# A change to a kernel

A Trainium2 kernel in raw Bass. Each change is traced through the code before it is run; then its result is given, and at the end why.

## The inputs

From the reference program:

~~~python
D_MODEL = 1024
BATCH = 1
SEQ = 256
DEPTH = 1
RMS_EPS = 1e-6
NEG_BIG = -1e30
TINY = 1e-20
HG_HEADS = 4
HG_DK = 128
HG_DV = 128
HG_CHUNK = 64
MOBA_HEADS = 4
MOBA_DH = 128
MOBA_BLOCK = 256
MOBA_TOPK = 3
MOBA_Q_CHUNK = 32
DSA_HEADS = 4
DSA_DH = 128
DSA_KV_RANK = 256
IDX_HEADS = 8
IDX_DIM = 64
DSA_TOPK_MAX = 256
DSA_Q_BLOCK = 128
REL_BUCKETS = 32
REL_MAX_DIST = 2048
N_BRANCH = 3
D_FF = ((8 * D_MODEL // 3 + 255) // 256) * 256
HG_W = HG_HEADS * HG_DV
MOBA_W = MOBA_HEADS * MOBA_DH
DSA_W = DSA_HEADS * DSA_DH
IN_SIZES = (HG_HEADS * HG_DK, HG_HEADS * HG_DK, HG_W, HG_W,
            MOBA_W, MOBA_W, MOBA_W,
            DSA_W, DSA_KV_RANK,
            IDX_HEADS * IDX_DIM, IDX_DIM, IDX_HEADS,
            N_BRANCH * D_MODEL)
IN_WIDTH = sum(IN_SIZES)
kernel_name = 'hybrid_hgrn2_moba_dsa_gated_block'
_drawn_inputs = setup_inputs
def setup_inputs(seed: int = 0) -> dict:
    key = jax.random.key(seed)
    ks = jax.random.split(key, 24)
    f32 = jnp.float32
    def nrm(k, shape, scale):
        return jax.random.normal(k, shape, f32) * scale
    def gain(k, shape):
        return 1.0 + 0.05 * jax.random.normal(k, shape, f32)
    return {
        'x': nrm(ks[0], (BATCH, SEQ, D_MODEL), 1.0),
        'w_in': nrm(ks[1], (DEPTH, D_MODEL, IN_WIDTH), D_MODEL ** -0.5),
        'pre_mix_norm': gain(ks[2], (DEPTH, D_MODEL)),
        'post_mix_norm': gain(ks[3], (DEPTH, D_MODEL)),
        'pre_ffn_norm': gain(ks[4], (DEPTH, D_MODEL)),
        'post_ffn_norm': gain(ks[5], (DEPTH, D_MODEL)),
        'hg_lb_logits': nrm(ks[6], (DEPTH, HG_HEADS * HG_DK), 0.5),
        'hg_norm_w': gain(ks[7], (DEPTH, HG_DV)),
        'dsa_kv_norm': gain(ks[8], (DEPTH, DSA_KV_RANK)),
        'dsa_w_uk': nrm(ks[9], (DEPTH, DSA_KV_RANK, DSA_HEADS, DSA_DH), DSA_KV_RANK ** -0.5),
        'dsa_w_uv': nrm(ks[10], (DEPTH, DSA_KV_RANK, DSA_HEADS, DSA_DH), DSA_KV_RANK ** -0.5),
        'idx_k_norm_w': gain(ks[11], (DEPTH, IDX_DIM)),
        'idx_k_norm_b': nrm(ks[12], (DEPTH, IDX_DIM), 0.02),
        'rel_bias': nrm(ks[13], (REL_BUCKETS, MOBA_HEADS + DSA_HEADS), 0.5),
        'w_branch_a': nrm(ks[14], (DEPTH, HG_W, D_MODEL), HG_W ** -0.5),
        'w_branch_b': nrm(ks[15], (DEPTH, MOBA_W, D_MODEL), MOBA_W ** -0.5),
        'w_branch_c': nrm(ks[16], (DEPTH, DSA_W, D_MODEL), DSA_W ** -0.5),
        'w_out': nrm(ks[17], (DEPTH, D_MODEL, D_MODEL), D_MODEL ** -0.5),
        'w_ffn_in': nrm(ks[18], (DEPTH, D_MODEL, 2 * D_FF), D_MODEL ** -0.5),
        'w_ffn_out': nrm(ks[19], (DEPTH, D_FF, D_MODEL), D_FF ** -0.5),
    }
def setup_inputs(seed=0):
    import zlib
    import numpy as np
    out = dict(_drawn_inputs(seed))
    spreads = {}
    factors = {'dsa_kv_norm': 2.813, 'hg_norm_w': 3.543}
    for name, (base, spread) in spreads.items():
        noise = np.random.default_rng([zlib.crc32(name.encode()), seed]).standard_normal(out[name].shape)
        drawn = base * np.exp(spread * noise) if base else spread * noise
        out[name] = __import__('jax').numpy.asarray(drawn.astype(out[name].dtype))
    for name, factor in factors.items():
        out[name] = (out[name] * factor).astype(out[name].dtype)
    return out
~~~

## The kernel

This version passes the check below. Parts that the changes do not touch are left out, as marked.

~~~python
from contextlib import ExitStack
import concourse.bass as bass
import numpy as np
from concourse import mybir
F32 = mybir.dt.float32
F32R = mybir.dt.float32r
U8 = mybir.dt.uint8
ALU = mybir.AluOpType
ACT = mybir.ActivationFunctionType
AX = mybir.AxisListType
P = 128
D = 1024
S = 256
TT = S // P
KT = D // P
H = 4
HW = H * P
# ... lines 18 to 27 left out
BUCKETS, TW, SKEW = 32, 384, 16
# ... lines 29 to 46 left out
BLOCKS = plan_blocks()
BLOCK = {n: b for b, (n, _, _) in enumerate(BLOCKS)}
def plan_units():
    units = []
    for b, (name, n, w) in enumerate(BLOCKS):
        if name == "out0":
            units += [(b + c, kt + k, w) for kt in (0, n // 2) for c in range(2) for k in range(0, n // 2, 2)]
        elif name != "out1":
            units += [(b, kt, w) for kt in range(0, n, 2)]
        if name == "dq":
            units += [(BLOCK["uk"], 0, HW), (BLOCK["uv"], 0, HW)]
    return units[:-2]
UNITS = plan_units()
OFFSETS = [int(v) for v in np.cumsum([0] + [P * 2 * w for _, _, w in UNITS])]
LAST_UNIT = {BLOCKS[b][0]: u for u, (b, _, _) in enumerate(UNITS)}
# ... lines 62 to 67 stand in the diff
NSTRIP = P // STRIP
IN_STRIP = [w for w in LEVELS if 2 * w <= STRIP]
HALF_STRIP = STRIP // 2
N_MASKS = len(IN_STRIP) * HALF_STRIP
JOBS = (["hT00", "hT10", "hT01", "hT11", "rel", "ckvT", "iqT0", "iqT1", "kc0", "kc1", "vc0", "vc1", "ikT"]
        + [f"ix{i}" for i in range(6)] + ["dqT0", "dqT1", "hfT0", "hfT1", "hqT0", "hqT1",
                                          "diag", "L1", "dl0", "dl1", "dl2", "L2", "L4", "L8", "mqT0", "mqT1", "L16",
# ... lines 75 to 81 left out
def bias_runs():
    n = np.arange(S)
    half = BUCKETS // 2
    nf = np.maximum(n, half).astype(np.float32)
    large = half + (np.log(nf / half) / np.log(2048 / half) * (BUCKETS - half)).astype(np.int32)
    return np.where(n < half, n, np.minimum(large, BUCKETS - 1))
def constants():
# ... lines 89 to 92 left out
    hot = np.zeros((BUCKETS + 1, TW), np.float32)
    bucket = bias_runs()
    for m in range(TW):
        dist = S - 1 - m
        hot[bucket[dist] if dist >= 0 else BUCKETS, m] = 1.0
    return eye, np.ascontiguousarray(strips), hot
COLS = {"pre_mix": (0, 8), "lb": (8, 12), "kv_norm": (12, 14), "ik_w": (14, 15), "ik_b": (15, 16)}
NCOLS = 16
def build_block(nc, w_stream, x_in, cols_in, eye_in, levels_in, hot_in, rel_in,
                hg_norm, post_mix, pre_ffn, post_ffn, out):
    ctx = ExitStack()
    with ctx:
        def sb(name, shape, dt=F32, stack=ctx):
            return stack.enter_context(nc.sbuf_tensor(name, shape, dt))
        def sem(name):
            return ctx.enter_context(nc.semaphore(name))
        ring = ExitStack()
        raw = sb("raw", [P, RING, 1024], stack=ring)
        ring.close()
        wl = sb("wl", [P, RING, 1024], F32R)
        wh = sb("wh", [P, SPLIT, 1024], F32R)
        hTh = sb("hTh", [P, KT, S], F32R)
        hTl = sb("hTl", [P, KT, S], F32R)
        eye = sb("eye", [P, P])
        cols = sb("cols", [P, NCOLS])
# ... lines 118 to 121 left out
        yh = [sb(f"yh{b}", [P, H, S], F32R) for b in range(3)]
        yl = [sb(f"yl{b}", [P, H, S], F32R) for b in range(3)]
# ... lines 124 to 129 left out
        ckvT = sb("ckvT", [P, RT, S], stack=early)
        ikT = sb("ikT", [P, S], stack=early)
        ckvh, ckvl = yh[0][:, 0:RT], yl[0][:, 0:RT]
        hqT = sb("hqT", [P, H, S], stack=early)
        iqT = hqT
        kT = sb("kT", [P, H, S], stack=early)
        pre = sb("pre", [P, H, S], stack=early)
        qp = sb("qp", [P, H, S], stack=early)
        near = sb("near", [P, H * TT, STRIP], stack=early)
        tri = sb("tri", [P, H, TW], stack=early)
        qT = sb("qT", [P, H, S], stack=early)
        kcT = sb("kcT", [P, H, S], stack=early)
# ... lines 142 to 145 left out
        bias = sb("bias", [P, 2 * H, S], stack=early)
        prob = sb("prob", [P, H * TW], stack=early)
        probT = sb("probT", [P, H * TW], stack=early)
        rel = sb("rel", [BUCKETS + 1, 2 * H], stack=early)
# ... lines 150 to 153 left out
        hot = work[0:BUCKETS + 1]
# ... lines 155 to 166 left out
        mTh = sb("mTh", [P, KT, S], F32R, stack=merging)
        mTl = sb("mTl", [P, KT, S], F32R, stack=merging)
        merged = sb("merged", [P, TT, D], stack=merging)
        h2 = sb("h2", [P, TT, D], stack=merging)
        mow = sb("mow", [P, TT, D], stack=merging)
        merging.close()
        fT_h = sb("fTh", [P, FT, S], F32R, stack=late)
        fT_l = sb("fTl", [P, FT, S], F32R, stack=late)
        late.close()
        bank = [ctx.enter_context(nc.psum_tensor(f"bank{b}", [P, 512], F32)) for b in range(8)]
# ... lines 177 to 182 stand in the diff
        bank_full = [sem(f"bank_full{b}") for b in range(8)]
        bank_read = [sem(f"bank_read{b}") for b in range(8)]
        x_loaded = [[sem(f"x_loaded{t}{c}") for c in range(2)] for t in range(TT)]
        eye_loaded, cols_loaded = sem("eye_loaded"), sem("cols_loaded")
        rel_loaded, post_loaded, hgn_loaded = sem("rel_loaded"), sem("post_loaded"), sem("hgn_loaded")
        x1_loaded, lvl_loaded = sem("x1_loaded"), sem("lvl_loaded")
        lb_ready, gates_scaled, sums_inverted = sem("lb_ready"), sem("gates_scaled"), sem("sums_inverted")
        tri_zeroed, tri_near = sem("tri_zeroed"), sem("tri_near")
        rel_row, rel_stored, bias_loaded = sem("rel_row"), sem("rel_stored"), sem("bias_loaded")
        act_step, dve_step, pool_step = sem("act_step"), sem("dve_step"), sem("pool_step")
        names = """
            ckv_high ckv_low ckv_ready down_mean down_rstd down_squares exp_done fT_high final_ready
            gates_ready h2_high h2_input h2_rstd hT_high hT_ready hg_sig ik_ready ik_rstd ik_squares
            lat_rstd lat_squares lb_delta level_built logits_max mT_high merged o_rstd o_squares
# ... lines 197 to 199 left out
        s = {n: sem(n) for n in names}
        def block_bank(name, t):
            n = BLOCK[name]
            return 2 * (n % 2) + t, n // 2
# ... lines 204 to 206 left out
        def wait_block(eng, name, t):
            b, n = block_bank(name, t)
            eng.wait_ge(bank_full[b], n + 1)
            return bank[b]
        def wait_job(eng, name):
            b, n = job_bank(name)
            eng.wait_ge(bank_full[b], n + 1)
            return bank[b]
        def block_read(name, t):
            b, n = block_bank(name, t)
            return bank_read[b], n + 1
        def job_read(name):
            b, n = job_bank(name)
            return bank_read[b], n + 1
        def after_job(eng, name):
            eng.wait_ge(*job_read(name))
        def after_block(eng, name):
            eng.wait_ge(*block_read(name, TT - 1))
        def wait_unit_used(eng, u):
            b, kt, _ = UNITS[u]
            name, n_kt, _ = BLOCKS[b]
            if kt + 2 == n_kt:
# ... lines 229 to 232 left out
            else:
                eng.wait_ge(unit_used, NOT_LAST[u])
        X_SS, X_RS, LAT_SS, LAT_RS, IK_MEAN, IK_SS, IK_RS = 0, 2, 4, 6, 8, 10, 12
        LB, OML, ONE = 16, 20, 24
# ... lines 237 to 241 left out
        def col(name, i=0):
            a = COLS[name][0] + i
            return cols[:, a:a + 1]
        def stat(i, n=1):
            return st[:, i:i + n]
        tri3 = tri[:]
        prob3 = prob[:].rearrange("p (h k) -> p h k", h=H)
        probT3 = probT[:].rearrange("p (h k) -> p h k", h=H)
        lvl3 = lvl[:].rearrange("p (l k) -> p l k", l=len(IN_STRIP))
        tri4 = tri[:].rearrange("p h (a k) -> p h a k", k=P)
        def half_kt(ap, t, j):
            return ap[:, 4 * j:4 * j + 4, t * P:(t + 1) * P]
        def heads(ap, n=H):
            return ap.rearrange("p (h k) -> p h k", h=n)
        def inp(t, j):
            return tmp[:, j] if t == 0 else probT[:, 512 * j:512 * (j + 1)]
        block = ctx.enter_context(nc.Block())
        @block.sync
        def _(sp):
            x_rows = x_in.rearrange("o (t p) d -> p (o t) d", p=P)
# ... lines 262 to 278 stand in the diff
                    sp.dma_start(scratch.rearrange("(h p m) -> h p m", h=2 * H, p=SKEW), rows).then_inc(rel_stored, 16)
                if BIAS_LOAD <= u < BIAS_LOAD + P // SKEW:
                    if u == BIAS_LOAD:
                        sp.wait_ge(rel_stored, 16)
                    q = (u - BIAS_LOAD) * SKEW
                    skewed = bass.AP(scratch.tensor, P - 1 - q, [[TW - 1, SKEW], [SKEW * TW, 2 * H], [1, S]])
                    sp.dma_start(bias[q:q + SKEW], skewed).then_inc(bias_loaded, 16)
                if u == FIRST_UNIT["branch11"] - 1:
                    sp.wait_ge(s["merged"], 4)
                    sp.dma_start(x1[:], x_rows).then_inc(x1_loaded, 16)
                    sp.dma_start(wf, pre_ffn.to_broadcast([P, D])).then_inc(x1_loaded, 16)
                if u == LAST_UNIT["down0"]:
                    sp.wait_ge(s["x1_ready"], TT)
                    sp.dma_start(post[:], post_ffn.to_broadcast([P, D])).then_inc(post_loaded, 16)
            y_rows = out.rearrange("o (t p) d -> p (o t) d", p=P)
            for t in range(TT):
                for c in range(2):
                    sl = slice(c * 512, (c + 1) * 512)
                    sp.wait_ge(s["final_ready"], 2 * t + c + 1)
                    sp.dma_start(y_rows[:, t, sl], mo[:, t, sl]).then_inc(s["stored"], 16)
            sp.wait_ge(s["stored"], 16 * 2 * TT)
        @block.scalar
        def _(act):
            last = [None]
            n_steps = [0]
            next_unit = [0]
            def did(ins, semaphore=None, value=None):
                if semaphore is None:
                    n_steps[0] += 1
                    semaphore, value = act_step, n_steps[0]
                ins.then_inc(semaphore, 1)
                last[0] = (semaphore, value)
            def settle():
                act.wait_ge(*last[0])
            def high_until(u_end):
# ... lines 314 to 347 stand in the diff
                    act.wait_ge(x_loaded[t][c], 16)
                    if t or c:
                        settle()
                    did(act.activation(relu[:, c], x0[:, t, c * 512:(c + 1) * 512], ACT.Square,
                                       accum_out=stat(OUT_P + 2 * t + c)), s["x_squares"], 2 * t + c + 1)
            act.wait_ge(s["lb_delta"], 1)
            did(act.activation(stat(ONE, H), stat(ONE, H), ACT.Exp), s["one_exp"], 1)
            high_until(7)
            def stage_copy(name, slot, w, src_units):
                high_until(src_units)
                act.wait_ge(s["x_rstd"], 1)
                for t in range(TT):
                    ps = wait_block(act, name, t)
                    did(act.activation(stage[:, slot, t, 0:w], ps[:, 0:w], ACT.Copy, scale=stat(X_RS + t)), *block_read(name, t))
# ... lines 362 to 366 left out
            def copy_jobs(jobs, dst):
                for i, name in enumerate(jobs):
                    ps = wait_job(act, name)
                    did(act.activation(dst(i), ps[:, 0:512], ACT.Copy), *job_read(name))
            def flat(ap, i):
                return ap[:, 2 * i:2 * i + 2, :].rearrange("p h t -> p (h t)")
            high_until(12)
            after_job(act, "ckvT")
            did(act.activation(ckvh, ckvT[:], ACT.Copy), s["ckv_high"], 1)
            high_until(13)
            copy_jobs(["iqT0"], lambda i: flat(iqT, 0))
            high_until(15)
# ... lines 379 to 381 left out
            high_until(18)
            copy_jobs(["vc0", "vc1"], lambda i: vc[:, i, :])
            for i in range(6):
                high_until(19 + i // 2)
# ... lines 386 to 388 left out
                did(act.activation(relu[:, i % 2], ps[:, 0:512], ACT.Relu, scale=DI ** -0.5), *job_read(f"ix{i}"))
            stage_copy("hf", 0, 512, 21)
            high_until(22)
            copy_jobs(["dqT0", "dqT1"], lambda i: flat(qT, i))
            high_until(24)
            for i in range(2):
                ps = wait_job(act, f"hfT{i}")
                did(act.activation(flat(pre, i), ps[:, 0:512], ACT.Sigmoid))
                did(act.activation(flat(kT, i), ps[:, 0:512], ACT.Sigmoid, scale=-1.0), *job_read(f"hfT{i}"))
            act.wait_ge(lb_ready, 1)
            settle()
            for h in range(H):
                did(act.activation(kT[:, h], kT[:, h], ACT.Copy, scale=stat(OML + h)))
                did(act.activation(pre[:, h], pre[:, h], ACT.Identity, bias=stat(LB + h), scale=stat(OML + h)), gates_scaled, h + 1)
            wait_job(act, "ikT")
            stage_copy("hq", 1, 512, 25)
            high_until(27)
# ... lines 406 to 417 left out
            def probT_copy(jobs):
                for i, name in enumerate(jobs):
                    ps = wait_job(act, name)
                    did(act.activation(probT[:, 512 * i:512 * (i + 1)], ps[:, 0:512], ACT.Copy), *job_read(name))
            def y_high(jobs, b, k):
                for i, name in enumerate(jobs):
                    ps = wait_job(act, name)
                    did(act.activation(flat(yh[b], i), ps[:, 0:512], ACT.Copy), s["y_high"], 2 * k + i + 1)
            def tokens(name, dst, units):
                high_until(units)
                for t in range(TT):
                    ps = wait_block(act, name, t)
                    did(act.activation(dst[:, t, :], ps[:, 0:512], ACT.Copy, scale=stat(X_RS + t)), *block_read(name, t))
            def normalise(k):
                act.wait_ge(sums_inverted, k + 1)
                for t in range(TT):
                    for h in range(H):
                        row = prob3[:, h, 0:P] if t == 0 else prob3[:, h, P:TW]
                        ins = act.activation(row, row, ACT.Copy, scale=stat(RCP + 8 * k + t * H + h))
# ... lines 437 to 440 left out
            def spread_near():
                act.wait_ge(tri_zeroed, 1)
                after_job(act, "L16")
                for n in range(NSTRIP):
                    sl = slice(n * STRIP, (n + 1) * STRIP)
                    did(act.activation(tri4[sl, :, 0:3:2, sl], near[sl].rearrange("p (h t) k -> p h t k", t=TT), ACT.Copy), tri_near, n + 1)
# ... lines 447 to 473 left out
            def gates(i, c):
                b = BRANCHES[i]
                name = f"gate{b}{c}"
                high_until(LAST_UNIT[name] + 4)
                if c:
                    after_block(act, f"branch{b}0")
                for t in range(TT):
                    ps = wait_block(act, name, t)
                    did(act.activation(sig[:, b, t], ps[:, 0:512], ACT.Sigmoid, scale=stat(X_RS + t)), *block_read(name, t))
            gates(0, 0)
            high_until(51)
# ... lines 485 to 487 left out
            high_until(54)
            y_high(["yaT0", "yaT1"], 0, 2)
            gates(2, 0)
            high_until(FIRST_UNIT[f"gate{BRANCHES[0]}1"] + 5)
            for j in range(2):
                ps = wait_job(act, f"mT{j}")
                did(act.activation(flat(mTh, j), ps[:, 0:512], ACT.Copy), s["mT_high"], j + 1)
# ... lines 495 to 497 left out
            high_until(LAST_UNIT["branch01"] + 6)
            for j in range(2, 4):
                ps = wait_job(act, f"mT{j}")
                did(act.activation(flat(mTh, j), ps[:, 0:512], ACT.Copy), s["mT_high"], j + 1)
            def out_squares(t, c):
                ps = wait_block(act, f"out{c}", t)
                settle()
                did(act.activation(tmp[:, c], ps[:, 0:512], ACT.Square, scale=ROOT, accum_out=stat(OUT_P + 2 * t + c)), s["out_squares"], 2 * t + c + 1)
            def h2_high(t):
                for j in range(2):
                    ps = wait_job(act, f"h2T{t}{j}")
                    did(act.activation(half_kt(hTh, t, j), heads(ps[:]), ACT.Copy), s["h2_high"], 2 * t + j + 1)
            high_until(FIRST_UNIT["fg0"] + 1)
# ... lines 511 to 514 left out
            high_until(FIRST_UNIT["fg0"] + 3)
            out_squares(1, 1)
            h2_high(1)
            high_until(FIRST_UNIT["fg0"] + 5)
# ... lines 519 to 522 left out
            def silu(name, j, w):
# ... lines 524 to 526 left out
                for t in range(TT):
                    ps = wait_block(act, name, t)
                    ins = act.activation(fg[:, j % 2, t, 0:w], ps[:, 0:w], ACT.Silu, scale=stat(X1_RS + t))
# ... lines 530 to 533 left out
            def f_high(j, n):
                for i in range(2 * j, 2 * j + n):
                    ps = wait_job(act, f"fT{i}")
                    did(act.activation(fT_h[:, 2 * i:2 * i + 2, :].rearrange("p k t -> p (k t)"), ps[:, 0:512], ACT.Copy),
                        s["fT_high"], i + 1)
            for j in range(5):
                if j:
                    high_until(LAST_UNIT[f"fu{j - 1}"] + 6)
                    f_high(j - 1, 2)
                high_until(LAST_UNIT[f"fg{j}"] + 4)
                silu(f"fg{j}", j, 512)
            high_until(LAST_UNIT["fu4"] + 6)
            f_high(4, 2)
            high_until(LAST_UNIT["fgu"] + 4)
            silu("fgu", 5, 256)
            high_until(LAST_UNIT["fgu"] + 7)
            f_high(5, 1)
            for c in range(2):
                high_until(LAST_UNIT[f"down{c}"] + 4)
                for t in range(TT):
                    ps = wait_block(act, f"down{c}", t)
                    settle()
                    did(act.activation(tmp[:, t], ps[:, 0:512], ACT.Square, scale=ROOT, accum_out=stat(DN_P + 2 * t + c)),
                        s["down_squares"], 2 * c + t + 1)
        @block.vector
        def _(dve):
            last = [None]
            n_steps = [0]
            next_unit = [0]
            def did(ins, semaphore=None, value=None):
                if semaphore is None:
                    n_steps[0] += 1
                    semaphore, value = dve_step, n_steps[0]
                ins.then_inc(semaphore, 1)
                last[0] = (semaphore, value)
            def settle():
                if last[0] is not None:
                    dve.wait_ge(*last[0])
            def low_until(u_end):
# ... lines 573 to 606 stand in the diff
            did(dve.tensor_tensor(stat(X_SS, 2), parts[:, :, 0], parts[:, :, 1], ALU.add), s["out_sums"], 1)
            low_until(5)
            dve.wait_ge(s["one_exp"], 1)
            did(dve.reciprocal(stat(OML, H), stat(ONE, H)))
            settle()
            did(dve.tensor_tensor(stat(OML, H), stat(OML, H), stat(ONE, H), ALU.mult))
            settle()
            did(dve.tensor_tensor(stat(LB, H), stat(OML, H), stat(OML, H), ALU.subtract))
            settle()
            did(dve.tensor_scalar(stat(OML, H), stat(LB, H), -1.0, 1.0, ALU.mult, ALU.add), lb_ready, 1)
            low_until(6)
            ps = wait_job(dve, "rel")
            did(dve.tensor_copy(rel8, ps[0:2 * H, 0:TW]), *job_read("rel"))
            low_until(9)
            dve.wait_ge(s["lat_rstd"], 1)
            for t in range(TT):
                did(dve.tensor_scalar(stage[:, 0, t, 0:RK], stage[:, 0, t, 0:RK], stat(LAT_RS + t), None, ALU.mult),
# ... lines 624 to 626 left out
            a = COLS["kv_norm"][0]
            did(dve.tensor_tensor(ckvT[:], heads(ps[:], RT), cols[:, a:a + RT].rearrange("p (k o) -> p k o", o=1).to_broadcast([P, RT, S]), ALU.mult),
                *job_read("ckvT"))
            low_until(12)
            dve.wait_ge(s["ckv_high"], 1)
            did(dve.tensor_tensor(ckvl, ckvT[:], ckvh.bitcast(F32), ALU.subtract), s["ckv_low"], 1)
# ... lines 633 to 636 left out
            did(dve.tensor_scalar(stat(IK_MEAN, 2), stat(IK_MEAN, 2), -1.0 / DI, None, ALU.mult))
# ... lines 638 to 640 left out
            did(dve.tensor_scalar(iws[:], stage[:, 1, :, 256 + DI:256 + DI + NI], NI ** -0.5, None, ALU.mult))
            settle()
            did(dve.tensor_tensor(ikn[:, :, 0:DI], ikc[:], ikc[:], ALU.mult))
# ... lines 644 to 648 left out
            for t in range(TT):
                for c in range(2):
                    did(dve.tensor_scalar(ikn[:, t, c * DI:(c + 1) * DI], ikc[:, t], stat(IK_RS + t), None, ALU.mult),
# ... lines 652 to 654 left out
            did(dve.tensor_scalar(ikT[:], ps[:, 0:S], col("ik_w"), col("ik_b"), ALU.mult, ALU.add), *job_read("ikT"))
# ... lines 656 to 658 left out
            def add_heads(i):
                after_job(dve, f"ix{i}")
# ... lines 661 to 663 left out
                for k, h in enumerate(its_heads):
                    part = relu[:, i % 2, k * w:(k + 1) * w]
                    settle()
                    if h == 0:
                        ins = dve.tensor_scalar(row, part, iws[:, t, h:h + 1], None, ALU.mult)
                    else:
                        ins = dve.scalar_tensor_tensor(out=row, in0=part, scalar=iws[:, t, h:h + 1], in1=row, op0=ALU.mult, op1=ALU.add)
# ... lines 671 to 678 left out
            def diagonal():
                eye_s = strips[:, N_MASKS:].rearrange("p (o k) -> p o k", o=1).to_broadcast([P, H * TT, STRIP])
                ps = wait_job(dve, "diag")
                did(dve.tensor_tensor(near[:], heads(ps[:, 0:H * S // NSTRIP], H * TT), eye_s, ALU.mult), *job_read("diag"))
            def level(i):
                w = LEVELS[i]
                ps = wait_job(dve, f"L{w}")
                if w in IN_STRIP:
                    settle()
                    g = STRIP // (2 * w)
                    mask = lvl3[:, i, :].rearrange("p (o g k) -> p o g k", o=1, k=w).to_broadcast([P, H * TT, g, w])
                    upper = near[:].rearrange("p c (g two k) -> p c g two k", two=2, k=w)[:, :, :, 1, :]
                    src = ps[:, 0:H * TT * HALF_STRIP].rearrange("p (c g k) -> p c g k", c=H * TT, k=w)
                    did(dve.copy_predicated(upper, mask, src), *job_read(f"L{w}"))
# ... lines 693 to 695 left out
                for j in range(0, P, 2 * w):
                    src = ps[j:j + w, 0:H * TT * w].rearrange("p (h t k) -> p h t k", h=H, t=TT)
                    ins = dve.tensor_copy(tri4[j:j + w, :, 0:3:2, j + w:j + 2 * w], src)
                    if j + 2 * w < P:
                        did(ins)
                did(ins, *job_read(f"L{w}"))
            dve.wait_ge(s["score_ready"], 2)
            for r in range(NKEEP // 8):
                src = score if r == 0 else work
# ... lines 705 to 723 left out
            def logits(pre_, k, head0):
                for i in range(3):
                    ps = wait_job(dve, f"{pre_}l{i}")
                    if i == 0:
                        bs = bias[:, head0:head0 + H, P:S]
                        dst = prob3[:, :, 0:P]
                        src = heads(ps[:])
                    else:
# ... lines 732 to 734 left out
                        src = heads(ps[:], 2)
# ... lines 736 to 846 left out
            def weigh(t, c):
                sl = slice(c * 512, (c + 1) * 512)
                ps = wait_block(dve, f"out{c}", t)
                dve.wait_ge(s["out_squares"], 2 * t + c + 1)
                did(dve.tensor_tensor(mow[:, t, sl], ps[:], pw[:, sl], ALU.mult))
                if c == 0:
                    did(dve.tensor_tensor(mo[:, t, sl], ps[:], post[:, sl], ALU.mult), *block_read(f"out{c}", t))
            def second_input(t):
# ... lines 855 to 860 left out
                for c in range(2):
                    sl = slice(c * 512, (c + 1) * 512)
                    did(dve.scalar_tensor_tensor(out=h2[:, t, sl], in0=mow[:, t, sl], scalar=stat(OUT_RS + t), in1=h2[:, t, sl],
                                                 op0=ALU.mult, op1=ALU.add), s["h2_input"], 2 * t + c + 1)
            def h2_low(t):
                for j in range(2):
                    ps = wait_job(dve, f"h2T{t}{j}")
                    dve.wait_ge(s["h2_high"], 2 * t + j + 1)
                    did(dve.tensor_tensor(half_kt(hTl, t, j), heads(ps[:]), half_kt(hTh, t, j).bitcast(F32), ALU.subtract),
                        *job_read(f"h2T{t}{j}"))
# ... lines 871 to 878 left out
            for t in range(TT):
                did(dve.tensor_tensor(mo[:, t, 512:D], wait_block(dve, "out1", t)[:], post[:, 512:D], ALU.mult), *block_read("out1", t))
            low_until(FIRST_UNIT["fg0"] + 5)
            for t in range(TT):
                settle()
                did(dve.scalar_tensor_tensor(out=x1[:, t], in0=mo[:, t], scalar=stat(OUT_RS + t), in1=x1[:, t],
                                             op0=ALU.mult, op1=ALU.add), s["x1_ready"], t + 1)
            def up(name, j, w, off):
# ... lines 887 to 892 left out
                for t in range(TT):
                    ps = wait_block(dve, name, t)
                    settle()
                    did(dve.scalar_tensor_tensor(out=fa[:, j % 2, t, 0:w], in0=ps[:, off:off + w], scalar=stat(X1_RS + t),
                                                 in1=fg[:, j % 2, t, 0:w], op0=ALU.mult, op1=ALU.mult), *block_read(name, t))
            def f_low(j, n):
                for i in range(2 * j, 2 * j + n):
                    ps = wait_job(dve, f"fT{i}")
                    dve.wait_ge(s["fT_high"], i + 1)
                    did(dve.tensor_tensor(fT_l[:, 2 * i:2 * i + 2, :].rearrange("p k t -> p (k t)"), ps[:, 0:512],
                                          fT_h[:, 2 * i:2 * i + 2, :].rearrange("p k t -> p (k t)").bitcast(F32), ALU.subtract),
                        *job_read(f"fT{i}"))
# ... lines 905 to 916 left out
            low_until(len(UNITS))
            dve.wait_ge(post_loaded, 32)
            for c in range(2):
                for t in range(TT):
                    sl = slice(c * 512, (c + 1) * 512)
# ... lines 922 to 929 left out
                    did(dve.tensor_tensor(mo[:, t, sl], ps[:], post[:, sl], ALU.mult))
                    if c:
                        dve.wait_ge(s["down_rstd"], t + 1)
                        settle()
                        for k in range(2):
                            sk = slice(k * 512, (k + 1) * 512)
                            did(dve.scalar_tensor_tensor(out=mo[:, t, sk], in0=mo[:, t, sk], scalar=stat(DN_RS + t), in1=x1[:, t, sk],
                                                         op0=ALU.mult, op1=ALU.add), s["final_ready"], 2 * t + k + 1)
        @block.gpsimd
        def _(pool):
            last = [None]
            n_steps = [0]
            def did(ins, semaphore=None, value=None):
                if semaphore is None:
                    n_steps[0] += 1
                    semaphore, value = pool_step, n_steps[0]
                ins.then_inc(semaphore, 1)
                last[0] = (semaphore, value)
            def settle():
                pool.wait_ge(*last[0])
            did(pool.memset(rel[BUCKETS:BUCKETS + 1, :], NEG), rel_row, 1)
# ... lines 951 to 957 stand in the diff
            def rstd(dst, src, n, count, done, value=1):
                settle()
                did(pool.tensor_scalar(stat(RMS_TMP, n), stat(src, n), 1.0 / count, EPS, ALU.mult, ALU.add))
                settle()
                did(pool.tensor_tensor(stat(dst, n), stat(RMS_TMP, n), stat(HALF, n), ALU.pow), done, value)
            pool.wait_ge(s["out_sums"], 1)
# ... lines 964 to 974 left out
            after_job(pool, "hqT1")
# ... lines 976 to 978 left out
            did(pool.tensor_tensor(qp[:], hqT[:], pre[:], ALU.mult), s["level_built"], 1)
            for i, w in enumerate(LEVELS):
                g = H * S // (2 * w)
                k_lo, _ = halves(kT[:], w)
                _, q_up = halves(qp[:], w)
# ... lines 984 to 986 left out
                did(pool.tensor_tensor(k_lo, k_lo, f_up.to_broadcast([P, g, w]), ALU.mult))
                did(pool.tensor_tensor(q_up, q_up, f_lo.to_broadcast([P, g, w]), ALU.mult), s["level_built"], i + 2)
                if w < LEVELS[-1]:
                    settle()
                    did(pool.tensor_tensor(f_up, f_up, f_lo, ALU.mult))
            pool.wait_ge(s["o_sums"], 2)
            rstd(O_RS, O_SS, 8, P, s["o_rstd"])
            def root(dst, src, done, value):
                did(pool.tensor_tensor(stat(dst), stat(src), stat(HALF), ALU.pow), done, value)
# ... lines 996 to 1004 left out
        def _(pe):
            next_unit = [0]
            next_job = [0]
            def begin(name):
                assert JOBS[next_job[0]] == name, (JOBS[next_job[0]], name)
# ... lines 1010 to 1013 left out
                return bank[b]
            def end(name, ins):
                ins.then_inc(bank_full[job_bank(name)[0]], 1)
            def lhs_of(name):
                if name.startswith("branch"):
                    b = int(name[6])
                    return yh[b], yl[b]
                if name.startswith("out"):
                    return mTh, mTl
                if name.startswith("down"):
# ... lines 1024 to 1037 stand in the diff
                bk, n = block_bank(name, t)
                if kt0 == 0 and n:
# ... lines 1040 to 1047 stand in the diff
                        ins = pe.matmul(bank[bk][:, 0:w], lhs[:, kt, t * P:(t + 1) * P], rhs[:, k], start=first, stop=final)
                if kt0 + 2 == n_kt:
                    ins.then_inc(bank_full[bk], 1)
                elif t == TT - 1:
                    ins.then_inc(unit_used, 1)
            def units(u_end):
                while next_unit[0] <= u_end:
                    for t in range(TT):
                        products(next_unit[0], t)
                    next_unit[0] += 1
            def units_by_tile(u_end):
                for t in range(TT):
                    for u in range(next_unit[0], u_end + 1):
                        products(u, t)
                next_unit[0] = u_end + 1
            def transposes(name, sources):
                ps = begin(name)
                for i, src in enumerate(sources):
                    ins = pe.transpose(ps[:, i * P:(i + 1) * P], src, eye[:])
                end(name, ins)
            def tiles(src, h0=None):
                return [src[:, t, (h0 + k) * P:(h0 + k + 1) * P] for k in range(2) for t in range(TT)]
            def input_transposes(t, j):
                pe.wait_ge(x_loaded[t][j], 16)
# ... lines 1072 to 1093 stand in the diff
            products(2, 1)
            next_unit[0] = 3
            units(4)
            pe.wait_ge(rel_loaded, 32)
            pe.wait_ge(rel_row, 1)
            ps = begin("rel")
            end("rel", pe.matmul(ps[0:2 * H, 0:TW], rel[:], hot, start=True, stop=True))
# ... lines 1101 to 1109 left out
            u = next_unit[0]
            wait_weights(u)
            for i in range(2):
                ps = begin(f"kc{i}")
                for k in range(2):
                    h = 2 * i + k
                    for r in range(RT):
                        for w_, c_ in ((wh, ckvh), (wl, ckvh), (wh, ckvl)):
                            at = r * HW + h * P
                            ins = pe.matmul(ps[:, k * S:(k + 1) * S], w_[:, u % (SPLIT if w_ is wh else RING), at:at + P], c_[:, r, :],
                                            start=r == 0 and w_ is wh and c_ is ckvh, stop=r == RT - 1 and c_ is ckvl)
# ... lines 1121 to 1123 left out
            for t in range(TT):
                ps = begin(f"vc{t}")
                for r in range(RT):
                    for c_, w_ in ((ckvh, wh), (ckvh, wl), (ckvl, wh)):
                        ins = pe.matmul(ps[:], c_[:, r, t * P:(t + 1) * P], w_[:, u % (SPLIT if w_ is wh else RING), r * HW:(r + 1) * HW],
                                        start=r == 0 and w_ is wh and c_ is ckvh, stop=r == RT - 1 and c_ is ckvl)
                end(f"vc{t}", ins)
            next_unit[0] = u + 1
# ... lines 1132 to 1134 left out
            after_job(pe, "iqT1")
            after_job(pe, "ikT")
# ... lines 1137 to 1156 left out
            def logits(kind):
                for i in range(3):
                    ps = begin(f"{kind}l{i}")
                    for k in range(H if i == 0 else 2):
                        h = k if i == 0 else 2 * (i - 1) + k
                        t, w = (0, P) if i == 0 else (1, S)
# ... lines 1163 to 1167 left out
            def values(kind, v):
                for i in range(2):
                    ps = begin(f"{kind}O{i}")
                    for k in range(2):
                        h = 2 * i + k
                        pe.matmul(ps[:, k * S:(k + 1) * S], v[:, 0, h * P:(h + 1) * P], probT3[:, h, 0:S], start=True, stop=False)
                        ins = pe.matmul(ps[:, k * S + P:(k + 1) * S], v[:, 1, h * P:(h + 1) * P], probT3[:, h, S:TW], start=False, stop=True)
# ... lines 1175 to 1181 left out
            after_job(pe, "hqT1")
            pe.wait_ge(s["gates_ready"], 1)
            ps = begin("diag")
            for c, h, t in tokens_of:
                for j in range(0, P, STRIP):
                    at = slice(t * P + j, t * P + j + STRIP)
                    ins = pe.matmul(ps[j:j + STRIP, c * STRIP:(c + 1) * STRIP], kT[:, h, at], hqT[:, h, at], start=True, stop=True)
            end("diag", ins)
            def level(i):
# ... lines 1191 to 1193 left out
                for c, h, t in tokens_of:
                    if w in IN_STRIP:
                        for j in range(0, P, STRIP):
                            at = slice(t * P + j, t * P + j + STRIP)
# ... lines 1198 to 1335 left out
    for b, kt, w in UNITS:
# ... lines 1337 to 1345 left out
        elif name in ("uk", "uv"):
# ... lines 1347 to 1359 left out
def kernel(x, w_in, pre_mix_norm, post_mix_norm, pre_ffn_norm, post_ffn_norm, hg_lb_logits, hg_norm_w, dsa_kv_norm,
# ... lines 1361 to 1370 left out
    eye, levels, hot = constants()
# ... lines 1372 to 1390 left out
~~~

## The check

Each version is built for the chip and then run in the instruction-level simulator with its race detector on. The run must end, and the outputs must be finite and agree with the reference within bounds. A version can fail by a data race, a semaphore race, a deadlock, NaN or inf, wrong values, a read of memory that it has not written, or a refusal by the build. The simulator fills memory that was never written with NaN and refuses most reads of bytes that still belong to an earlier tile. The race detector takes semaphore waits and drains, with what follows from them, as order. Queue order serves between TensorE's matmuls and transposes, except in the row-tile case below; on another engine it does not order a compute instruction's write after an earlier compute instruction's read, whatever the distance. It also counts as data races, when nothing orders them, two engines on one PSUM bank and 32-partition quadrant, reads included; two matmuls from different row tiles of one tiling mode into one bank and quadrant; and two Pool instructions in which different Q7 cores both read or both write the same 16 partitions, the cores being counted from each operand's start partition. A wait on an engine's compute instruction covers its earlier compute instructions. Most reads of SBUF or PSUM bytes last written under another tensor's name are refused, padding included.

## Change 1, to the kernel above

~~~diff
--- before.py
+++ after.py
@@ -62,6 +62,8 @@
 FIRST_UNIT = {BLOCKS[b][0]: u for u, (b, _, _) in reversed(list(enumerate(UNITS)))}
 NOT_LAST = list(int(v) for v in np.cumsum([kt + 2 != BLOCKS[b][1] for b, kt, _ in UNITS]))
 RING, SPLIT = 10, 6
+EARLY = 2
+FIRST_TILES = [(0, 0), (0, 1), (1, 0), (1, 1), (0, 2), (1, 2), (0, 3), (1, 3)]
 BIAS_STORE, BIAS_LOAD = 14, 18
 LEVELS = [1, 2, 4, 8, 16, 32, 64]
 STRIP = 32
@@ -177,6 +179,7 @@
         scratch = nc.dram_tensor("bias_scratch", [2 * H * SKEW * TW], F32, kind="Internal").ap()
         raw_loaded = [sem(f"raw_loaded{i}") for i in range(RING)]
         half_high, half_low = sem("half_high"), sem("half_low")
+        half_loaded = [[sem(f"half_loaded{u}{k}") for k in range(2)] for u in range(EARLY)]
         warm_set, hT_low = sem("warm_set"), sem("hT_low")
         high_done, low_done, unit_used = sem("high_done"), sem("low_done"), sem("unit_used")
         half_set = sem("half_set")
@@ -262,17 +265,29 @@
             def x_half(t, c):
                 sl = slice(c * 512, (c + 1) * 512)
                 sp.dma_start(x0[:, t, sl], x_rows[:, t, sl]).then_inc(x_loaded[t][c], 16)
+            def half_unit(u, k):
+                w = UNITS[u][2]
+                src = w_stream[OFFSETS[u]:OFFSETS[u + 1]].rearrange("(p n) -> p n", p=P)
+                sl = slice(k * w, (k + 1) * w)
+                sp.dma_start(raw[:, u, sl], src[:, sl]).then_inc(half_loaded[u][k], 16)
             x_half(0, 0)
+            half_unit(0, 0)
+            x_half(1, 0)
+            half_unit(0, 1)
+            half_unit(1, 0)
+            half_unit(1, 1)
+            x_half(0, 1)
+            x_half(1, 1)
             for u, (b, kt, w) in enumerate(UNITS):
+                if u < EARLY:
+                    continue
                 if u >= RING:
                     wait_unit_used(sp, u - RING)
                 src = w_stream[OFFSETS[u]:OFFSETS[u + 1]].rearrange("(p n) -> p n", p=P)
                 sp.dma_start(raw[:, u % RING, 0:2 * w], src).then_inc(raw_loaded[u % RING], 16)
-                if u == 0:
-                    x_half(1, 0)
-                if u == 1:
-                    x_half(0, 1)
-                    x_half(1, 1)
+                if u == EARLY:
+                    sp.dma_start(hot, hot_in).then_inc(rel_loaded, 16)
+                    sp.dma_start(rel[0:BUCKETS, :], rel_in).then_inc(rel_loaded, 16)
                 if u == BIAS_STORE:
                     after_job(sp, "rel")
                     rows = rel8.rearrange("h (o m) -> h o m", o=1).to_broadcast([2 * H, SKEW, TW])
@@ -314,34 +329,49 @@
                 while next_unit[0] <= min(u_end, len(UNITS) - 1):
                     u = next_unit[0]
                     w = UNITS[u][2]
-                    act.wait_ge(raw_loaded[u % RING], 16 * (u // RING + 1))
+                    assert u >= EARLY
+                    act.wait_ge(raw_loaded[u % RING], 16 * (u // RING + (u % RING >= EARLY)))
                     if u >= SPLIT:
                         wait_unit_used(act, u - SPLIT)
-                    a = w if u == 0 else 0
-                    did(act.activation(wh[:, u % SPLIT, a:2 * w], raw[:, u % RING, a:2 * w], ACT.Copy), high_done, u + 1)
+                    did(act.activation(wh[:, u % SPLIT, 0:2 * w], raw[:, u % RING, 0:2 * w], ACT.Copy), high_done, u + 1 - EARLY)
                     next_unit[0] += 1
+            act.dma_start(cols[:], cols_in).then_inc(cols_loaded, 16)
             act.dma_start(eye[:], eye_in).then_inc(eye_loaded, 16)
-            act.dma_start(cols[:], cols_in).then_inc(cols_loaded, 16)
             act.wait_ge(half_set, 1)
             did(act.activation(stat(ZERO), stat(HALF), ACT.Exp))
-            act.dma_start(hot, hot_in).then_inc(rel_loaded, 16)
-            act.dma_start(rel[0:BUCKETS, :], rel_in).then_inc(rel_loaded, 16)
             def input_high(n, t, j):
                 after_job(act, f"hT{t}{j}")
                 did(act.activation(half_kt(hTh, t, j), heads(inp(t, j)), ACT.Copy), s["hT_high"], n)
-            act.wait_ge(raw_loaded[0], 16)
-            did(act.activation(wh[:, 0, 0:512], raw[:, 0, 0:512], ACT.Copy), half_high, 1)
-            input_high(1, 0, 0)
-            high_until(1)
-            input_high(2, 1, 0)
-            input_high(3, 0, 1)
+            def half_high_part(u, k):
+                w = UNITS[u][2]
+                sl = slice(k * w, (k + 1) * w)
+                act.wait_ge(half_loaded[u][k], 16)
+                did(act.activation(wh[:, u, sl], raw[:, u, sl], ACT.Copy), half_high, 2 * u + k + 1)
+            def first_high(n):
+                t, kt = FIRST_TILES[n]
+                ps = wait_job(act, f"hT{t}0")
+                did(act.activation(hTh[:, kt, t * P:(t + 1) * P], ps[:, kt * P:(kt + 1) * P], ACT.Copy, scale=col("pre_mix", kt)), s["hT_high"], n + 1)
+            half_high_part(0, 0)
+            act.wait_ge(cols_loaded, 16)
+            first_high(0)
+            first_high(1)
+            first_high(2)
+            half_high_part(0, 1)
+            first_high(3)
+            half_high_part(1, 0)
+            first_high(4)
+            first_high(5)
+            half_high_part(1, 1)
+            first_high(6)
+            first_high(7)
+            next_unit[0] = EARLY
+            input_high(9, 0, 1)
             high_until(2)
-            input_high(4, 1, 1)
+            input_high(10, 1, 1)
             high_until(3)
             act.dma_start(strips[:], levels_in).then_inc(lvl_loaded, 16)
             act.dma_start(hgn[:], hg_norm.to_broadcast([P, P])).then_inc(hgn_loaded, 16)
             act.dma_start(post[:], post_mix.to_broadcast([P, D])).then_inc(post_loaded, 16)
-            act.wait_ge(s["hT_ready"], 2)
             act.wait_ge(hT_low, 1)
             for t in range(TT):
                 for c in range(2):
@@ -573,34 +603,51 @@
                 while next_unit[0] <= min(u_end, len(UNITS) - 1):
                     u = next_unit[0]
                     w = UNITS[u][2]
-                    a = w if u == 0 else 0
-                    dve.wait_ge(high_done, u + 1)
-                    did(dve.tensor_tensor(wl[:, u % RING, a:2 * w], raw[:, u % RING, a:2 * w],
-                                          wh[:, u % SPLIT, a:2 * w].bitcast(F32), ALU.subtract), low_done, u + 1)
+                    assert u >= EARLY
+                    dve.wait_ge(high_done, u + 1 - EARLY)
+                    did(dve.tensor_tensor(wl[:, u % RING, 0:2 * w], raw[:, u % RING, 0:2 * w],
+                                          wh[:, u % SPLIT, 0:2 * w].bitcast(F32), ALU.subtract), low_done, u + 1 - EARLY)
                     next_unit[0] += 1
             def flat(ap, i):
                 return ap[:, 2 * i:2 * i + 2, :].rearrange("p h t -> p (h t)")
-            did(dve.memset(qp[:], 1.0), warm_set, 1)
+            did(dve.memset(qp[:, 0], 1.0), warm_set, 1)
             dve.wait_ge(cols_loaded, 16)
-            a, b_ = COLS["lb"]
-            did(dve.tensor_tensor(stat(ONE, H), cols[:, a:b_], cols[:, a:b_], ALU.subtract), s["lb_delta"], 1)
             def scale_input(t, j):
                 ps = wait_job(dve, f"hT{t}{j}")
                 w4 = cols[:, 4 * j:4 * j + 4].rearrange("p (k o) -> p k o", o=1).to_broadcast([P, 4, P])
                 did(dve.tensor_tensor(heads(inp(t, j)), heads(ps[:]), w4, ALU.mult), *job_read(f"hT{t}{j}"))
-            def low_input(t):
-                dve.wait_ge(s["hT_high"], t + 1)
-                did(dve.tensor_tensor(half_kt(hTl, t, 0), heads(inp(t, 0)), half_kt(hTh, t, 0).bitcast(F32), ALU.subtract),
-                    s["hT_ready"], t + 1)
-            scale_input(0, 0)
-            dve.wait_ge(half_high, 1)
-            did(dve.tensor_tensor(wl[:, 0, 0:512], raw[:, 0, 0:512], wh[:, 0, 0:512].bitcast(F32), ALU.subtract), half_low, 1)
-            low_input(0)
-            low_until(1)
-            scale_input(1, 0)
+            def half_low_part(u, k):
+                w = UNITS[u][2]
+                sl = slice(k * w, (k + 1) * w)
+                dve.wait_ge(half_high, 2 * u + k + 1)
+                did(dve.tensor_tensor(wl[:, u, sl], raw[:, u, sl], wh[:, u, sl].bitcast(F32), ALU.subtract), half_low, 2 * u + k + 1)
+            def first_low(n):
+                t, kt = FIRST_TILES[n]
+                ps = wait_job(dve, f"hT{t}0")
+                dve.wait_ge(s["hT_high"], n + 1)
+                at = slice(t * P, (t + 1) * P)
+                ins = dve.scalar_tensor_tensor(out=hTl[:, kt, at], in0=ps[:, kt * P:(kt + 1) * P], scalar=col("pre_mix", kt),
+                                               in1=hTh[:, kt, at].bitcast(F32), op0=ALU.mult, op1=ALU.subtract)
+                did(ins, s["hT_ready"], n + 1)
+            first_low(0)
+            half_low_part(0, 0)
+            first_low(1)
+            first_low(2)
+            half_low_part(0, 1)
+            first_low(3)
+            half_low_part(1, 0)
+            first_low(4)
+            first_low(5)
+            half_low_part(1, 1)
+            first_low(6)
+            first_low(7)
+            next_unit[0] = EARLY
             scale_input(0, 1)
-            low_input(1)
+            low_until(2)
             scale_input(1, 1)
+            low_until(3)
+            a, b_ = COLS["lb"]
+            did(dve.tensor_tensor(stat(ONE, H), cols[:, a:b_], cols[:, a:b_], ALU.subtract), s["lb_delta"], 1)
             low_until(4)
             dve.wait_ge(s["x_squares"], 4)
             parts = stat(OUT_P, 4).rearrange("p (t c) -> p t c", c=2)
@@ -951,7 +998,7 @@
             settle()
             did(pool.memset(stat(HALF, 8), -0.5), half_set, 1)
             for t in range(TT):
-                pool.wait_ge(s["hT_high"], t + 3)
+                pool.wait_ge(s["hT_high"], t + 9)
                 did(pool.tensor_tensor(half_kt(hTl, t, 1), heads(inp(t, 1)), half_kt(hTh, t, 1).bitcast(F32), ALU.subtract),
                     hT_low, t + 1)
             did(pool.memset(tri[:], 0.0), tri_zeroed, 1)
@@ -1024,14 +1071,12 @@
                     return fT_h, fT_l
                 return hTh, hTl
             def wait_weights(u):
-                pe.wait_ge(low_done, u + 1)
+                pe.wait_ge(low_done, u + 1 - EARLY)
             def products(u, t):
                 b, kt0, w = UNITS[u]
                 name, n_kt, _ = BLOCKS[b]
                 high, low = lhs_of(name)
-                if (u, t) == (0, 0):
-                    pe.wait_ge(half_low, 1)
-                elif t == 0:
+                if t == 0:
                     wait_weights(u)
                 rh = wh[:, u % SPLIT, 0:2 * w].rearrange("p (k n) -> p k n", k=2)
                 rl = wl[:, u % RING, 0:2 * w].rearrange("p (k n) -> p k n", k=2)
@@ -1040,8 +1085,6 @@
                     pe.wait_ge(bank_read[bk], n)
                 for k in range(2):
                     kt = kt0 + k
-                    if (u, t, k) == (0, 0, 1):
-                        wait_weights(0)
                     for lhs, rhs in ((high, rh), (high, rl), (low, rh)):
                         first = kt == 0 and lhs is high and rhs is rh
                         final = kt == n_kt - 1 and lhs is low
@@ -1072,22 +1115,35 @@
                 transposes(f"hT{t}{j}", [x0[:, t, (4 * j + k) * P:(4 * j + k + 1) * P] for k in range(4)])
             def warm(n):
                 for _ in range(n):
-                    pe.matmul(bank[3][:, 0:P], qp[:, 0, 0:P], qp[:, 1, 0:P], start=True, stop=True)
+                    pe.matmul(bank[3][:, 0:P], qp[:, 0, 0:P], qp[:, 0, P:S], start=True, stop=True)
+            def early_products(u, k):
+                b, kt0, w = UNITS[u]
+                kt = kt0 + k
+                high, low = (a[:, u, k * w:(k + 1) * w] for a in (wh, wl))
+                pe.wait_ge(half_high, 2 * u + k + 1)
+                for t in range(TT):
+                    ps = bank[block_bank(BLOCKS[b][0], t)[0]]
+                    at = slice(t * P, (t + 1) * P)
+                    pe.wait_ge(s["hT_ready"], FIRST_TILES.index((t, kt)) + 1)
+                    pe.matmul(ps[:, 0:w], hTh[:, kt, at], high, start=kt == 0, stop=False)
+                    pe.matmul(ps[:, 0:w], hTl[:, kt, at], high, start=False, stop=False)
+                    if t == 0:
+                        pe.wait_ge(half_low, 2 * u + k + 1)
+                    ins = pe.matmul(ps[:, 0:w], hTh[:, kt, at], low, start=False, stop=False)
+                if k:
+                    ins.then_inc(unit_used, 1)
             pe.wait_ge(warm_set, 1)
-            warm(6)
+            warm(7)
             pe.wait_ge(eye_loaded, 16)
             input_transposes(0, 0)
-            warm(4)
-            pe.wait_ge(s["hT_ready"], 1)
-            products(0, 0)
             input_transposes(1, 0)
+            early_products(0, 0)
+            early_products(0, 1)
             input_transposes(0, 1)
-            products(1, 0)
+            early_products(1, 0)
             input_transposes(1, 1)
-            pe.wait_ge(s["hT_ready"], 2)
-            products(0, 1)
-            products(1, 1)
-            next_unit[0] = 2
+            early_products(1, 1)
+            next_unit[0] = EARLY
             pe.wait_ge(hT_low, 1)
             products(2, 0)
             pe.wait_ge(hT_low, 2)
~~~

### Trace

1. The diff, hunk by hunk.
 - Constants: adds `EARLY = 2` and `FIRST_TILES`, eight (t, kt) pairs.
 - Semaphores: adds four `half_loaded[u][k]`.
 - SP: units 0 and 1 load as halves into `raw[:, 0]` and `raw[:, 1]`; the x halves keep their order but change place among these loads; `hot` and `rel` loads move here after unit 2.
 - ACT: `raw_loaded` and `high_done` counts shift; `cols` loads before `eye`; `half_high_part` writes `wh`; `first_high` reads PSUM of `hT00`/`hT10` and writes `hTh`; `input_high` counts become 9 and 10; the `hT_ready` wait before the squares is removed.
 - DVE: `low_done` shifts; the memset covers `qp[:, 0]`; `lb_delta` moves later; `first_low` reads PSUM and `hTh` and writes `hTl`; `scale_input(0, 0)` and `scale_input(1, 0)` disappear.
 - Pool: waits on `hT_high` for `t + 9`.
 - PE: `wait_weights` shifts; `products` loses its unit 0 cases; `warm` changes; `early_products` handles units 0 and 1.

2. Loads. Slot 0 formerly received unit 0 on `raw_loaded[0]`. Now unit 10 gives its first 16, and the wait is `16 * (1 + False)` = 16. Unit 2 waits 16 * (0 + True) = 16. Unit 12 waits 32, its second load in slot 2. Unit 20 waits 32, its second counted load in slot 0. Each half has its own semaphore with a single DMA, so no mixed completions arise. The counts hold.

3. Weight counts. Unit 2 is the first to increment `high_done`, to `u + 1 - EARLY` = 1; DVE waits for 1 and raises `low_done` to 1; PE waits for 1. Unit 3 gives 2 everywhere. `half_high` runs 1, 2, 3, 4 for (0,0), (0,1), (1,0), (1,1) on ACT, and DVE waits on `2 * u + k + 1` in the same order. These agree.

4. Could reuse of slot 0 of `wh` at unit 6 overtake an early reader? ACT waits on use of unit 0. `early_products(0, 1)` increments `unit_used` on its last t = 1 matmul, after PE waited `half_low` 2. That wait covers the DVE reads of `raw` and `wh`, and TensorE matmuls complete in order. `early_products(1, 1)` gives the second increment, as `NOT_LAST` expects for kt 0 and 2 of an eight-tile block. Closed by `if k: ins.then_inc(unit_used, 1)`.

5. Accumulation. In `early_products`, `start=kt == 0` falls only on the first high-by-high matmul of each t; t = 0 and t = 1 use different banks by `2 * (n % 2) + t`. All later ones have start false. Both transposed inputs 0 and 1 are issued before the groups, and `stop` comes from `products` at the final kt. `hT_ready` values: (0,0) waits 1, (1,0) waits 3, (0,1) waits 2, (1,1) waits 4; each is incremented by DVE after the matching `hT_high`, so `hTh` is covered too.

6. Operands. `col("pre_mix", kt)` is a [P, 1] SBUF scalar; ACT waits `cols_loaded` after `half_high_part(0, 0)`, DVE waits before `first_low(0)`. `first_low` takes one PSUM tensor and one SBUF tensor, within the VectorE limit of one PSUM tensor input. `warm` reads `qp[:, 0, 0:P]` and `qp[:, 0, P:S]`, all within the 256 columns set by the memset. `rel` needs `rel_loaded` 32, and two SP DMAs give 32.

7. Now the PSUM readers. ACT runs `first_high(0)`, `first_high(1)`, `first_high(2)` with no wait on DVE between them:
 - `ps = wait_job(act, f"hT{t}0")` only waits for PE's transposes.
 - n = 0 reads `hT00` columns 0:128 and raises `hT_high` to 1.
 - n = 1 reads `hT00` columns 128:256, the same bank, all 128 partitions.
 DVE's `first_low(0)` waits `hT_high` for 1 and then reads `ps[:, 0:P]` of `hT00`. Does anything order `first_low(0)` against `first_high(1)`? ACT would have to wait until `first_low(0)` is done, say on `hT_ready`, or DVE until `first_high(1)` is, say on `hT_high` 2. Neither wait exists; `first_low(0)` is released exactly as ACT goes on to n = 1. Both engines access one 2 KiB bank and all four quadrants, unordered. The Trainium skill's PSUM page states that ScalarE-read with VectorE-read on one bank and quadrant raises `PSUM_COLLISION`, even at disjoint columns, and returns wrong data. The check counts it as a data race, reads included.

8. Middle and last trips. n = 3 is (1, 1): ACT reads `hT10` while DVE's `first_low(2)` for (1, 0) is released at `hT_high` 3; the interposed `half_high_part(0, 1)` waits only on a DMA. n = 7 is (1, 3) on `hT10`: DVE's `first_low(5)` for (1, 2) is released at 6 and nothing makes ACT wait for it. The old code read each such bank only once, by DVE in `scale_input`, and ACT took its input from SBUF.

9. Removed increments. The deleted calls `scale_input(0, 0)` and `scale_input(1, 0)` carried `*job_read("hT00")` and `*job_read("hT10")`. The new readers increment only `hT_high` and `hT_ready`. So `bank_read` of those two banks is one short for the rest of the kernel. DVE's `rel` copy increments `job_read("rel")`, whose stated value counts the earlier jobs in its bank, and later `after_job` waits use such values. The bodies of `job_bank` and `begin` are not printed, so which later job sticks first cannot be read off; any `after_job` wait for a job in either bank asks for one more increment than has been made up to then. A stall is very likely soon after the input stage, at or after `begin("rel")`.

10. Remaining places. Pool's `t + 9` matches `input_high(9, 0, 1)` and `input_high(10, 1, 1)`; `scale_input(0, 1)` and `(1, 1)` still increment `job_read`, which `after_job(act, ...)` meets. ACT's wait for `lb_delta` follows its `high_until(3)`, and DVE needs no unit beyond 3 for that, so no cycle appears there. Squares read `x0` after `x_loaded`; the removed `hT_ready` wait guarded no buffer visible in the printed lines.

11. Weighing. Two faults stand: the unordered ACT and DVE reads of the `hT00` bank, present on every schedule and reached with the second input tile, and the missing `bank_read` increments, which should stall the kernel later. The bank conflict is met first, so a data race report is expected, with deadlock as the alternative if the stall is what gets reported.

Verdict before the run: it fails with a data race (chance of passing: 3 in 100).

### Result

The version failed with a data race.

~~~text
PsumBankConflict: PSUM bank conflict (core 0): DVE READ(bank4) and the earlier Activation READ(bank4) both use PSUM bank 4, partitions 0-31, and nothing orders them: the earlier instruction is Activation instruction #6 and engine DVE is only synchronized with Activation instructions through #5.
Prior Instruction I-391 : ACT Activation wait:S[bank_full4]>=1 out=[dt.float32r@hTh_set+256:[[2048, 128], [1, 128]]] in=[dt.float32@bank4_set+128:[[512, 128], [1, 128]], 0, dt.float32@cols_set+1:[[16, 128], [1, 1]], 0] func=ActivationFunctionType.Copy  update:S[hT_high]++1
Current Instruction I-1196 : DVE TensorScalarPtr wait:S[hT_high]>=1 out=[dt.float32r@hTl_set:[[2048, 128], [1, 128]]] in=[dt.float32@bank4_set:[[512, 128], [1, 128]], dt.float32@cols_set:[[16, 128], [1, 1]], dt.float32@hTh_set:[[2048, 128], [1, 128]]] op0=AluOpType.mult reverse0=False op1=AluOpType.subtract reverse1=False apply_transpose=False is_tensor_scalar_addr=False is_scalar_tensor_tensor=True is_tensor_tensor_scan=False negate_second_output=False  update:S[hT_ready]++1
~~~

## Trying a fix

Steps 7 and 9 hold. I-1196 is `first_low(0)`, released by `S[hT_high]>=1`; I-391 is `first_high(1)`, Activation #6, on bank 4. Removing `scale_input(0, 0)` and `(1, 0)` lost sole readership and `bank_read`. Restoring both supplies both; the `hT_ready` wait comes back with the copies in `inp`.

~~~diff
--- before.py
+++ after.py
@@ -350,6 +350,6 @@
             def first_high(n):
                 t, kt = FIRST_TILES[n]
-                ps = wait_job(act, f"hT{t}0")
-                did(act.activation(hTh[:, kt, t * P:(t + 1) * P], ps[:, kt * P:(kt + 1) * P], ACT.Copy, scale=col("pre_mix", kt)), s["hT_high"], n + 1)
+                after_job(act, f"hT{t}0")
+                did(act.activation(hTh[:, kt, t * P:(t + 1) * P], inp(t, 0)[:, kt * P:(kt + 1) * P], ACT.Copy), s["hT_high"], n + 1)
             half_high_part(0, 0)
             act.wait_ge(cols_loaded, 16)
@@ -373,4 +373,5 @@
             act.dma_start(hgn[:], hg_norm.to_broadcast([P, P])).then_inc(hgn_loaded, 16)
             act.dma_start(post[:], post_mix.to_broadcast([P, D])).then_inc(post_loaded, 16)
+            act.wait_ge(s["hT_ready"], len(FIRST_TILES))
             act.wait_ge(hT_low, 1)
             for t in range(TT):
@@ -624,12 +625,12 @@
             def first_low(n):
                 t, kt = FIRST_TILES[n]
-                ps = wait_job(dve, f"hT{t}0")
                 dve.wait_ge(s["hT_high"], n + 1)
                 at = slice(t * P, (t + 1) * P)
-                ins = dve.scalar_tensor_tensor(out=hTl[:, kt, at], in0=ps[:, kt * P:(kt + 1) * P], scalar=col("pre_mix", kt),
-                                               in1=hTh[:, kt, at].bitcast(F32), op0=ALU.mult, op1=ALU.subtract)
+                ins = dve.tensor_tensor(hTl[:, kt, at], inp(t, 0)[:, kt * P:(kt + 1) * P], hTh[:, kt, at].bitcast(F32), ALU.subtract)
                 did(ins, s["hT_ready"], n + 1)
+            scale_input(0, 0)
             first_low(0)
             half_low_part(0, 0)
+            scale_input(1, 0)
             first_low(1)
             first_low(2)
~~~

DVE becomes the only reader of the `hT00` and `hT10` banks and raises each `bank_read` once; ACT waits for that, and DVE's subtraction waits on `hT_high`. The order has no cycle: `scale_input(1, 0)` precedes `first_low(2)`. The main new risk is reuse of `inp`, likely by `relu`; the wait for eight `hT_ready` steps covers ACT and DVE reads. A slip elsewhere in the change could still show, but a pass is likely. Chance of passing: 85 in 100.

The patched version passed the check.

The pass bears out DVE as the one reader of the `hT00` and `hT10` results, since the reported conflict is gone; it does not test the restored `bank_read` steps apart from that. The patched version was not run on a chip. The patch cures the fault, but gives up ACT's direct PSUM reads and per-tile scaling: each `hT{t}0` is scaled whole before its first tile. No run tested the `hT_ready` wait alone; its need, a reuse of `inp` by `relu`, is a guess at left-out lines. `act.wait_ge(cols_loaded, 16)` is now redundant before `first_high`.

## Why change 1 failed

The check's rule decides the case: two engines may not use one PSUM bank and 32-partition quadrant unordered, reads included, whichever columns. Before the change only DVE read the `hT00` and `hT10` results from their banks, through `scale_input`, and ACT copied from SBUF via `inp(t, j)`. A chip would be harmed if the reads overlap: the Trainium skill's PSUM page measures `PSUM_COLLISION` and mostly wrong data for ScalarE-read against VectorE-read, even at disjoint columns.

The trace in hindsight. The forecast was right. Step 7 decided it, naming `first_low(0)` against `first_high(1)`, the very pair in the message. Step 9's missing `job_read("hT00")` and `job_read("hT10")` increments are real in the printed lines. The stall it predicted never showed by itself, and where it would come rested on the unprinted `job_bank` and `begin`. The patched version lacks both faults, since `scale_input` is again the sole reader and makes those increments, so its pass leaves the stall untested. Step 10 found nothing printed that the removed `hT_ready` wait guarded; the patch restores that wait along with the use of `inp(t, 0)`, and whether it is needed stays open.

To carry over. When a change lets a second engine use a PSUM bank, check that semaphore waits order each access of the one engine against each access of the other that shares a 32-partition quadrant, reads included and whatever the columns. Where a reader is removed, check that the bank-release increment it made, if later waits count it, has a successor.
